# Start of each layer: sharing the sum of squares and the inverse root between ScalarE and VectorE, moved weight splits, and extra matmuls that keep TensorE busy

A Trainium2 kernel in raw Bass, reviewed for correctness before it was run.

## The reference

~~~python
import math
import jax
import jax.numpy as jnp
from jax import lax
import numpy as np
D_MODEL = 2048
BATCH = 1
SEQ = 512
DEPTH = 2
D_MIX = D_MODEL
N_GROUPS = 4
GROUP_W = D_MIX // N_GROUPS
ROPE_THETA = 500000.0
NORM_EPS = 1e-6
Q_BLOCK = 128
RW_HEAD = 64
RW_HEADS = GROUP_W // RW_HEAD
RW_DECAY_LORA = 32
RW_A_LORA = 32
RW_V_LORA = 32
RW_GN_EPS = 64e-5
RW_COLS = 3 * GROUP_W + RW_DECAY_LORA + RW_A_LORA
ML_HEADS = 4
ML_HEAD = GROUP_W // ML_HEADS
ML_CONV = 4
ML_CHUNK = 64
ML_COLS = 4 * GROUP_W + 2 * ML_HEADS
MLA_HEADS = 4
MLA_V = GROUP_W // MLA_HEADS
MLA_NOPE = 128
MLA_ROPE = 64
MLA_QK = MLA_NOPE + MLA_ROPE
MLA_Q_LORA = 384
MLA_KV_LORA = 256
MLA_COLS = MLA_Q_LORA + MLA_KV_LORA + MLA_ROPE
DA_HEADS = 4
DA_V = GROUP_W // DA_HEADS
DA_QK = DA_V // 2
DA_ROT = DA_QK // 4
DA_COLS = 3 * GROUP_W
IN_WIDTHS = (D_MIX, RW_COLS, ML_COLS, MLA_COLS, DA_COLS)
N_IN = sum(IN_WIDTHS)
kernel_name = 'hybrid_rwkv7_mlstm_mla_diffattn_parallel_heads'
def _split(a, widths):
    idx = [int(i) for i in np.cumsum(widths)[:-1]]
    return jnp.split(a, idx, axis=-1)
def rms_norm(x, g, eps=NORM_EPS):
    xf = x.astype(jnp.float32)
    return xf * lax.rsqrt(jnp.mean(xf * xf, -1, keepdims=True) + eps) * g.astype(jnp.float32)
def rope_tables(T, rot_dim):
    inv = ROPE_THETA ** (-jnp.arange(0, rot_dim, 2, dtype=jnp.float32) / rot_dim)
    ang = jnp.arange(T, dtype=jnp.float32)[:, None] * inv[None, :]
    return jnp.cos(ang), jnp.sin(ang)
def apply_rope(x, cos, sin):
    half = x.shape[-1] // 2
    extra = x.ndim - 3
    c = cos.reshape((cos.shape[0],) + (1,) * extra + (half,))
    s = sin.reshape((sin.shape[0],) + (1,) * extra + (half,))
    x1, x2 = x[..., :half], x[..., half:]
    return jnp.concatenate([x1 * c - x2 * s, x2 * c + x1 * s], axis=-1)
def _token_shift(p, mu):
    prev = jnp.pad(p, ((0, 0), (1, 0), (0, 0)))[:, :-1]
    return p + (prev - p) * mu
def _causal_dwconv(x, w, b):
    K, C = w.shape
    out = lax.conv_general_dilated(x, w.astype(x.dtype)[:, None, :], window_strides=(1,),
                                   padding=[(K - 1, 0)], dimension_numbers=('NWC', 'WIO', 'NWC'),
                                   feature_group_count=C)
    return out + b.astype(x.dtype)
def causal_attention_blocks(q, k, v, coeffs, scale):
    B, T, H, M, dk = q.shape
    nb = T // Q_BLOCK
    qb = jnp.moveaxis(q.astype(jnp.float32).reshape(B, nb, Q_BLOCK, H, M, dk), 1, 0)
    kf = k.astype(jnp.float32)
    vf = v.astype(jnp.float32)
    kpos = jnp.arange(T)
    neg = jnp.finfo(jnp.float32).min
    def one_block(args):
        q_blk, start = args
        qpos = start + jnp.arange(Q_BLOCK)
        s = jnp.einsum('bqhmd,bkhmd->bhmqk', q_blk, kf) * scale
        s = jnp.where(kpos[None, :] <= qpos[:, None], s, neg)
        p = jax.nn.softmax(s, axis=-1)
        attn = jnp.einsum('m,bhmqk->bhqk', coeffs, p)
        return jnp.einsum('bhqk,bkhv->bqhv', attn, vf)
    out = lax.map(one_block, (qb, jnp.arange(nb) * Q_BLOCK))
    return jnp.moveaxis(out, 0, 1).reshape(B, T, H, v.shape[-1])
def _group_norm(y, w, b, eps):
    H, N = y.shape[-2:]
    mu = jnp.mean(y, -1, keepdims=True)
    var = jnp.mean(jnp.square(y - mu), -1, keepdims=True)
    return (y - mu) * lax.rsqrt(var + eps) * w.reshape(H, N) + b.reshape(H, N)
def _wkv7_scan(r, w, k, v, kk, a):
    B, T, H, N = r.shape
    def step(S, inp):
        r_t, w_t, k_t, v_t, kk_t, a_t = inp
        sa = jnp.einsum('bhvk,bhk->bhv', S, -kk_t)
        S = S * w_t[:, :, None, :] + sa[..., None] * (kk_t * a_t)[:, :, None, :] + v_t[..., None] * k_t[:, :, None, :]
        return S, jnp.einsum('bhvk,bhk->bhv', S, r_t)
    xs = tuple(jnp.moveaxis(t, 1, 0) for t in (r, w, k, v, kk, a))
    _, y = lax.scan(step, jnp.zeros((B, H, N, N), jnp.float32), xs)
    return jnp.moveaxis(y, 0, 1)
def rwkv7_group(p, v_first, mu, w0, w_up, a0, a_up, v_res, k_k, k_a, r_k, ln_w, ln_b):
    B, T, _ = p.shape
    p = _token_shift(p.astype(jnp.float32), mu)
    r, k, v, wd, ad = _split(p, (GROUP_W, GROUP_W, GROUP_W, RW_DECAY_LORA, RW_A_LORA))
    decay = jnp.exp(-jnp.exp(-jax.nn.softplus(-(w0 + jnp.tanh(wd) @ w_up)) - 0.5))
    a = jax.nn.sigmoid(a0 + ad @ a_up)
    if v_res is None:
        v_first = v
    else:
        v0, v_dn, v_up = v_res
        v = v + (v_first - v) * jax.nn.sigmoid(v0 + (v @ v_dn) @ v_up)
    def hd(t):
        return t.reshape(B, T, RW_HEADS, RW_HEAD)
    kk = hd(k * k_k)
    kk = kk / jnp.maximum(jnp.sqrt(jnp.sum(kk * kk, -1, keepdims=True)), 1e-12)
    k = k * (1.0 + (a - 1.0) * k_a)
    r, k, v, decay, a = hd(r), hd(k), hd(v), hd(decay), hd(a)
    y = _wkv7_scan(r, decay, k, v, kk, a)
    y = _group_norm(y, ln_w, ln_b, RW_GN_EPS) + jnp.sum(r * k * r_k, -1, keepdims=True) * v
    return y.reshape(B, T, GROUP_W), v_first
def _mlstm_chunkwise(q, k, v, i_pre, log_f):
    B, H, T, dk = q.shape
    dv = v.shape[-1]
    L = ML_CHUNK
    NC = T // L
    q = q.reshape(B, H, NC, L, dk)
    k = k.reshape(B, H, NC, L, dk)
    v = v.reshape(B, H, NC, L, dv)
    ig = i_pre.reshape(B, H, NC, L)
    b = jnp.cumsum(log_f.reshape(B, H, NC, L), axis=-1)
    b_last = b[..., -1]
    g = b_last[..., None] - b + ig
    g_max = jnp.max(g, axis=-1)
    wgt = jnp.exp(g - g_max[..., None])
    C_chunk = jnp.einsum('bhcs,bhcsv,bhcsk->bhcvk', wgt, v, k)
    n_chunk = jnp.einsum('bhcs,bhcsk->bhck', wgt, k)
    def step(carry, inp):
        C, n, m = carry
        bl, gm, Cc, nc = inp
        m_new = jnp.maximum(bl + m, gm)
        a_old = jnp.exp(bl + m - m_new)
        a_new = jnp.exp(gm - m_new)
        C_new = a_old[..., None, None] * C + a_new[..., None, None] * Cc
        n_new = a_old[..., None] * n + a_new[..., None] * nc
        return (C_new, n_new, m_new), (C, n, m)
    init = (jnp.zeros((B, H, dv, dk), jnp.float32), jnp.zeros((B, H, dk), jnp.float32),
            jnp.zeros((B, H), jnp.float32))
    xs = (jnp.moveaxis(b_last, 2, 0), jnp.moveaxis(g_max, 2, 0),
          jnp.moveaxis(C_chunk, 2, 0), jnp.moveaxis(n_chunk, 2, 0))
    _, (C_prev, n_prev, m_prev) = lax.scan(step, init, xs)
    C_prev = jnp.moveaxis(C_prev, 0, 2)
    n_prev = jnp.moveaxis(n_prev, 0, 2)
    m_prev = jnp.moveaxis(m_prev, 0, 2)
    mask = jnp.tril(jnp.ones((L, L), dtype=bool))
    D = b[..., :, None] - b[..., None, :] + ig[..., None, :]
    D = jnp.where(mask, D, -jnp.inf)
    inter_log = b + m_prev[..., None]
    m_j = jnp.maximum(inter_log, jnp.max(D, axis=-1))
    s = jnp.einsum('bhcjd,bhcsd->bhcjs', q, k) * jnp.exp(D - m_j[..., None])
    inter_w = jnp.exp(inter_log - m_j)
    num = jnp.einsum('bhcjs,bhcsv->bhcjv', s, v) + inter_w[..., None] * jnp.einsum('bhcvk,bhcjk->bhcjv', C_prev, q)
    den = jnp.sum(s, axis=-1) + inter_w * jnp.einsum('bhck,bhcjk->bhcj', n_prev, q)
    h = num / jnp.maximum(jnp.abs(den), jnp.exp(-m_j))[..., None]
    return h.reshape(B, H, T, dv)
def mlstm_group(p, conv_w, conv_b, i_b, f_b, norm_g):
    B, T, _ = p.shape
    qk, v, o, ig, fg = _split(p.astype(jnp.float32), (2 * GROUP_W, GROUP_W, GROUP_W, ML_HEADS, ML_HEADS))
    qk = jax.nn.silu(_causal_dwconv(qk, conv_w, conv_b))
    q, k = _split(qk, (GROUP_W, GROUP_W))
    def hd(t):
        return t.reshape(B, T, ML_HEADS, ML_HEAD).transpose(0, 2, 1, 3)
    i_pre = jnp.transpose(ig + i_b, (0, 2, 1))
    log_f = jnp.transpose(jax.nn.log_sigmoid(fg + f_b), (0, 2, 1))
    h = _mlstm_chunkwise(hd(q), hd(k) * ML_HEAD ** -0.5, hd(v), i_pre, log_f)
    h = rms_norm(h.transpose(0, 2, 1, 3), norm_g.reshape(ML_HEADS, ML_HEAD))
    h = jax.nn.sigmoid(o).reshape(B, T, ML_HEADS, ML_HEAD) * h
    return h.reshape(B, T, GROUP_W)
def mla_group(p, cos, sin, q_norm_g, kv_norm_g, w_q_b, w_kv_b, q_g, k_g):
    B, T, _ = p.shape
    q_lat, kv_lat, k_pe = _split(p.astype(jnp.float32), (MLA_Q_LORA, MLA_KV_LORA, MLA_ROPE))
    q = (rms_norm(q_lat, q_norm_g) @ w_q_b).reshape(B, T, MLA_HEADS, MLA_QK)
    kv = (rms_norm(kv_lat, kv_norm_g) @ w_kv_b).reshape(B, T, MLA_HEADS, MLA_NOPE + MLA_V)
    k_nope, v = kv[..., :MLA_NOPE], kv[..., MLA_NOPE:]
    k = jnp.concatenate([k_nope, jnp.broadcast_to(k_pe[:, :, None, :], (B, T, MLA_HEADS, MLA_ROPE))], -1)
    q = rms_norm(q, q_g)
    k = rms_norm(k, k_g)
    q = jnp.concatenate([q[..., :MLA_NOPE], apply_rope(q[..., MLA_NOPE:], cos, sin)], -1)
    k = jnp.concatenate([k[..., :MLA_NOPE], apply_rope(k[..., MLA_NOPE:], cos, sin)], -1)
    o = causal_attention_blocks(q[:, :, :, None, :], k[:, :, :, None, :], v,
                                jnp.ones((1,), jnp.float32), MLA_QK ** -0.5)
    return o.reshape(B, T, GROUP_W)
def diff_attn_group(p, layer, cos, sin, q_g, k_g, lq1, lk1, lq2, lk2, sub_g):
    B, T, _ = p.shape
    q, k, v = _split(p.astype(jnp.float32), (GROUP_W, GROUP_W, GROUP_W))
    q = rms_norm(q.reshape(B, T, DA_HEADS, 2, DA_QK), q_g)
    k = rms_norm(k.reshape(B, T, DA_HEADS, 2, DA_QK), k_g)
    q = jnp.concatenate([apply_rope(q[..., :DA_ROT], cos, sin), q[..., DA_ROT:]], -1)
    k = jnp.concatenate([apply_rope(k[..., :DA_ROT], cos, sin), k[..., DA_ROT:]], -1)
    v = v.reshape(B, T, DA_HEADS, DA_V)
    lam_init = 0.8 - 0.6 * math.exp(-0.3 * layer)
    lam = (jnp.exp(jnp.sum(lq1.astype(jnp.float32) * lk1.astype(jnp.float32)))
           - jnp.exp(jnp.sum(lq2.astype(jnp.float32) * lk2.astype(jnp.float32))) + lam_init)
    coeffs = jnp.stack([jnp.ones((), jnp.float32), -lam])
    o = causal_attention_blocks(q, k, v, coeffs, DA_QK ** -0.5)
    o = rms_norm(o, sub_g) * (1.0 - lam_init)
    return o.reshape(B, T, GROUP_W)
def setup_inputs(seed: int = 0) -> dict:
    key = jax.random.key(seed)
    ks = iter(jax.random.split(key, 48))
    f32 = jnp.float32
    L = DEPTH
    G = GROUP_W
    def nrm(shape, scale):
        return scale * jax.random.normal(next(ks), shape, f32)
    def gain(shape):
        return 1.0 + nrm(shape, 0.02)
    return {
        'x': jax.random.normal(next(ks), (BATCH, SEQ, D_MODEL), f32),
        'norm_g': gain((L, D_MODEL)),
        'w_in': nrm((L, D_MODEL, N_IN), D_MODEL ** -0.5),
        'w_out': nrm((L, D_MIX, D_MODEL), D_MIX ** -0.5),
        'branch_beta': gain((L, N_GROUPS)),
        'rw_mu': jax.random.uniform(next(ks), (L, RW_COLS), f32),
        'rw_w0': jax.random.uniform(next(ks), (L, G), f32, -6.0, 1.0),
        'rw_w_up': nrm((L, RW_DECAY_LORA, G), 0.1 * RW_DECAY_LORA ** -0.5),
        'rw_a0': nrm((L, G), 0.1),
        'rw_a_up': nrm((L, RW_A_LORA, G), 0.1 * RW_A_LORA ** -0.5),
        'rw_v0': 1.0 + nrm((L - 1, G), 0.1),
        'rw_v_dn': nrm((L - 1, G, RW_V_LORA), G ** -0.5),
        'rw_v_up': nrm((L - 1, RW_V_LORA, G), 0.1 * RW_V_LORA ** -0.5),
        'rw_k_k': 0.85 + nrm((L, G), 0.05),
        'rw_k_a': 1.0 + nrm((L, G), 0.05),
        'rw_r_k': nrm((L, RW_HEADS, RW_HEAD), 0.1),
        'rw_ln_w': gain((L, G)),
        'rw_ln_b': nrm((L, G), 0.02),
        'ml_conv_w': nrm((L, ML_CONV, 2 * G), ML_CONV ** -0.5),
        'ml_conv_b': nrm((L, 2 * G), 0.02),
        'ml_i_b': nrm((L, ML_HEADS), 0.1),
        'ml_f_b': jax.random.uniform(next(ks), (L, ML_HEADS), f32, 3.0, 6.0),
        'ml_norm_g': gain((L, G)),
        'mla_q_norm_g': gain((L, MLA_Q_LORA)),
        'mla_kv_norm_g': gain((L, MLA_KV_LORA)),
        'mla_w_q_b': nrm((L, MLA_Q_LORA, MLA_HEADS * MLA_QK), MLA_Q_LORA ** -0.5),
        'mla_w_kv_b': nrm((L, MLA_KV_LORA, MLA_HEADS * (MLA_NOPE + MLA_V)), MLA_KV_LORA ** -0.5),
        'mla_q_g': gain((L, MLA_QK)),
        'mla_k_g': gain((L, MLA_QK)),
        'da_q_g': gain((L, DA_QK)),
        'da_k_g': gain((L, DA_QK)),
        'da_lq1': nrm((L, DA_QK), 0.1),
        'da_lk1': nrm((L, DA_QK), 0.1),
        'da_lq2': nrm((L, DA_QK), 0.1),
        'da_lk2': nrm((L, DA_QK), 0.1),
        'da_sub_g': gain((L, DA_V)),
    }
def reference(x, norm_g, w_in, w_out, branch_beta, rw_mu, rw_w0, rw_w_up, rw_a0, rw_a_up,
              rw_v0, rw_v_dn, rw_v_up, rw_k_k, rw_k_a, rw_r_k, rw_ln_w, rw_ln_b,
              ml_conv_w, ml_conv_b, ml_i_b, ml_f_b, ml_norm_g,
              mla_q_norm_g, mla_kv_norm_g, mla_w_q_b, mla_w_kv_b, mla_q_g, mla_k_g,
              da_q_g, da_k_g, da_lq1, da_lk1, da_lq2, da_lk2, da_sub_g):
    T = x.shape[1]
    cos_mla, sin_mla = rope_tables(T, MLA_ROPE)
    cos_da, sin_da = rope_tables(T, DA_ROT)
    v_first = None
    for l in range(DEPTH):
        h = rms_norm(x, norm_g[l]).astype(x.dtype)
        p = h @ w_in[l]
        z, p_rw, p_ml, p_mla, p_da = _split(p, IN_WIDTHS)
        v_res = None if l == 0 else (rw_v0[l - 1], rw_v_dn[l - 1], rw_v_up[l - 1])
        y_rw, v_first = rwkv7_group(p_rw, v_first, rw_mu[l], rw_w0[l], rw_w_up[l], rw_a0[l], rw_a_up[l],
                                    v_res, rw_k_k[l], rw_k_a[l], rw_r_k[l], rw_ln_w[l], rw_ln_b[l])
        y_ml = mlstm_group(p_ml, ml_conv_w[l], ml_conv_b[l], ml_i_b[l], ml_f_b[l], ml_norm_g[l])
        y_mla = mla_group(p_mla, cos_mla, sin_mla, mla_q_norm_g[l], mla_kv_norm_g[l],
                          mla_w_q_b[l], mla_w_kv_b[l], mla_q_g[l], mla_k_g[l])
        y_da = diff_attn_group(p_da, l, cos_da, sin_da, da_q_g[l], da_k_g[l],
                               da_lq1[l], da_lk1[l], da_lq2[l], da_lk2[l], da_sub_g[l])
        beta = branch_beta[l].astype(jnp.float32)
        y = jnp.concatenate([beta[0] * y_rw, beta[1] * y_ml, beta[2] * y_mla, beta[3] * y_da], axis=-1)
        y = y * jax.nn.silu(z.astype(jnp.float32))
        x = x + (y.astype(x.dtype) @ w_out[l]).astype(x.dtype)
    return x
_drawn_inputs = setup_inputs
def setup_inputs(seed=0):
    import zlib
    import numpy as np
    out = dict(_drawn_inputs(seed))
    spreads = {}
    factors = {'branch_beta': 5.024,
     'rw_w_up': 8.0,
     'rw_a0': 3.418,
     'rw_a_up': 3.329,
     'rw_v0': 5.938,
     'rw_v_dn': 7.558,
     'rw_v_up': 7.674,
     'rw_k_k': 3.189,
     'rw_k_a': 2.733,
     'rw_ln_w': 7.123,
     'rw_ln_b': 6.92,
     'ml_conv_b': 8.0,
     'ml_i_b': 64.0,
     'ml_norm_g': 8.0,
     'mla_q_norm_g': 8.0,
     'mla_kv_norm_g': 8.0,
     'mla_q_g': 8.0,
     'mla_k_g': 8.0,
     'da_q_g': 8.0,
     'da_k_g': 8.0,
     'da_lk1': 4.793,
     'da_lq2': 3.487,
     'da_sub_g': 8.0}
    for name, (base, spread) in spreads.items():
        noise = np.random.default_rng([zlib.crc32(name.encode()), seed]).standard_normal(out[name].shape)
        drawn = base * np.exp(spread * noise) if base else spread * noise
        out[name] = jnp.asarray(drawn.astype(out[name].dtype))
    for name, factor in factors.items():
        out[name] = (out[name] * factor).astype(out[name].dtype)
    return out
~~~

## The kernel before

This version passed the check below.

Parts that the change does not touch are left out, as marked.

~~~python
from contextlib import ExitStack
import math
import numpy as np
import concourse.bass as bass
from concourse import mybir
BF16 = mybir.dt.bfloat16
F32 = mybir.dt.float32
F32R = mybir.dt.float32r
ALU = mybir.AluOpType
ACT = mybir.ActivationFunctionType
AX = mybir.AxisListType.X
P = 128
D, T, DEPTH = 2048, 512, 2
NT = T // P
KT = D // P
G = 512
EPS = 1e-6
GN_EPS = 64e-5
HEADS = 4
RW_CHUNK = 64
NCH = T // RW_CHUNK
LEVELS = (2, 4, 8, 16, 32)
MASKED = -1e30
VAR_MIN = 1e-36
Z0 = 0
RW0 = D
RW_COLS = 3 * G + 64
# ... lines 28 to 30 left out
N_IN = DA0 + 3 * G
LANE = 32
PIECES = (
# ... lines 34 to 45 left out
NG = len(PIECES)
TOKEN_MAJOR = (G_MLV, G_DAV)
KV1, KPE_LORA, GATES = (4 * G_MISC + j for j in range(3))
STEPS = NG * KT
EARLY_K = 12
OUT_PARTS = ((0, EARLY_K), (EARLY_K, KT))
OUT = [(4 * q + c, c, k, k == k0, k == k1 - 1) for q, (k0, k1) in enumerate(OUT_PARTS) for c in range(4) for k in range(k0, k1)]
TAIL = 4 * (len(OUT_PARTS) - 1)
TAIL_K = KT - EARLY_K
EARLY = sum(q < TAIL for q, *_ in OUT)
ALL_STEPS = STEPS + len(OUT)
HI_FIRST, HI_LAST = 2 * KT, STEPS + EARLY + 4
N_RAW, N_SPLIT = 6, 4
SPLIT_AHEAD = STEPS + EARLY + 2
LOADED_AHEAD = SPLIT_AHEAD + N_RAW
STORE_LATER = KT + N_RAW + N_SPLIT - 3
Y_LOADS = STEPS - KT + 3 + N_RAW + N_SPLIT
def tiles_of(g):
    return 3 if g == G_MISC else 4
ROWS_OF_MEAN = (slice(0, 3), slice(3, 4))
PROJ_TILES = [(n, m) for n in range(STEPS) for m in range(tiles_of(n // KT))]
OUT_TILES = [(n, m) for n in range(STEPS, STEPS + EARLY) for m in range(4)]
FILL = dict(
    begin=4, la_first=36, la_sums=18, la_v=4, la_heads=(7, 7, 7, 7), la_qk=(18, 11, 13, 11),
    la_probs=(13, 13, 13, 13), la_turned=(3, 3, 3, 3), la_gate=(4, 4, 4, 4),
    rw_first=8, rw_lora=(13, 11, 11, 11), rw_factors=(26, 28, 28, 28), rw_turned=(5, 5, 5, 5),
    rw_gram=(4, 4, 4, 4), rw_x=(2, 2, 2, 2), rw_level=(1, 1, 1, 1), rw_step=(1, 1, 1, 1), rw_levels=(1, 1, 1, 1),
    rw_pu=(2, 2, 2, 2), rw_local=(4, 4, 4, 4), rw_outer=(1, 1, 1, 1), rw_state=(1, 1, 1, 1), rw_state_last=(0, 0, 0, 0),
    rw_carried=(3, 3, 3, 3), rw_gate=(13, 14, 13, 12),
    ml_first=25, ml_qk=(19, 6, 13, 13), ml_s=(8, 8, 8, 8), ml_h=(3, 3, 3, 3), ml_gate=(0, 0, 9, 0), ml_rest=(22, 15, 6, 12),
    da_first=20, da_sums=(14, 10, 10, 10), da_scores=(7, 7, 7, 7), da_half=(14, 16, 16, 16), da_turned=(3, 3, 3, 3),
    da_osq=(3, 4, 3, 3), da_gate=(9, 8, 9, 10))
COLS, _at = {}, 0
for _name, _n in (("rw_mu", 13), ("rw_w0", 4), ("rw_a0", 4), ("rw_v0", 4), ("rw_k_k", 4), ("rw_k_a", 4),
                  ("rw_r_k", 4), ("rw_ln_w", 4), ("rw_ln_b", 4), ("ml_conv_w", 32), ("ml_conv_b", 8),
                  ("ml_norm_g", 4), ("mla_q_norm_g", 3), ("mla_kv_norm_g", 2), ("mla_q_g", 2),
                  ("mla_k_g", 2), ("da_q_g", 1), ("da_k_g", 1), ("da_q_g_swapped", 1), ("da_k_g_swapped", 1), ("da_sub_g", 1), ("norm_g", 16),
                  ("gate_bias", 1), ("lambdas", 4)):
    COLS[_name] = _at
    _at += _n
N_PAR = _at
CONST = {}
# ... lines 88 to 96 left out
N_CONST = _at
ALWAYS = CONST["mask_b"][0]
RW_CONST = (ALWAYS, CONST["neg"][0])
LA_CONST = (CONST["rot_mla"][0], CONST["cos_da"][0])
DA_CONST = (CONST["cos_da"][0], CONST["late"][0])
ML_CONST = (CONST["late"][0], N_CONST)
SWAPPED = np.concatenate([np.arange(8, 16), np.arange(0, 8), np.arange(16, 64)])
def constants():
# ... lines 105 to 112 left out
    put("eps", np.tile(np.array([[EPS, GN_EPS]]), (P, 1)))
# ... lines 114 to 120 left out
    put("reset", np.tile((np.arange(T) % RW_CHUNK != 0) * 1.0, (P, 1)))
# ... lines 122 to 151 left out
def parameters(given):
    table = np.zeros((P, DEPTH, N_PAR + 4), np.float32)
    def put(name, layer, values, at=0):
        first = COLS[name]
        table[at:at + values.shape[1], layer, first:first + values.shape[0]] = values.T
# ... lines 157 to 177 left out
LATER_LAYERS = dict(FILL, rw_first=14, rw_lora=(7, *FILL["rw_lora"][1:]))
# ... lines 179 to 241 left out
PLANS = (planned(FILL), planned(LATER_LAYERS))
# ... lines 243 to 248 left out
def build(nc, a, out):
    with ExitStack() as ctx:
        def sb(name, shape, dt=F32):
            return ctx.enter_context(nc.sbuf_tensor(name, shape, dt))
        def sem(name):
            return ctx.enter_context(nc.semaphore(name))
# ... lines 255 to 267 left out
        ARENA = 24528
# ... lines 269 to 288 left out
        ps_proj = ctx.enter_context(nc.psum_tensor("ps_proj", [P, 4, 512], F32))
        ps = ctx.enter_context(nc.psum_tensor("ps", [P, 4, 512], F32))
        p_dram = nc.dram_tensor("projected", (4 * NG, P, T), F32, kind="Internal").ap()
        y_hi_dram = nc.dram_tensor("gated_hi", (EARLY_K, P, T), F32, kind="Internal").ap()
        y_lo_dram = nc.dram_tensor("gated_lo", (EARLY_K, P, T), F32, kind="Internal").ap()
        rows_dram = nc.dram_tensor("gate_rows", (HEADS, 2, T), F32, kind="Internal").ap()
# ... lines 295 to 380 left out
        cos_da, sin_da = const("cos_da", da_const, DA_CONST[0]), const("sin_da", da_const, DA_CONST[0])
        da_in = rg(2, T)
        da_v = rg(NT, G)
        da_sq, da_g = rg(2, T), rg(2, T)
        da_rs_at = rg.at
        da_rskq = rg(T + 2 * NT)
        da_rsk, da_rq = carve(da_rs_at, T), carve(da_rs_at + T, 2 * NT)
        da_p_at = rg.at
        da_p = rg(4, T)
        da_qk = carve(da_p_at, 2, T)
        da_sw = stage[:, 0:2, :]
        da_a = rg(NT, T)
        da_pt = rg(NT, T)
        da_o, da_osq, da_ors = da_rsk, rg(T), rg(T)
        da_z, da_yo, da_e = rg(T), rg(T), rg(T)
        da_mx, da_sum = rg(4), rg(8)
        da_p_first = da_pt[:, 0:2, :].rearrange("p a (b c) -> p (a b) c", b=2)
        x_junk = da_pt[:, 0:2, :].rearrange("p a b -> p (a b)")
        assert rg.at <= ARENA - NT * D, rg.at
        rg = Region()
        above_rw = Region(ml_early)
        ml_const = above_rw(ML_CONST[1] - ML_CONST[0])
        ml_lanes = above_rw(2, T)
        ml_gt, ml_sg = ml_lanes[:, 0, :], ml_lanes[:, 1, :]
        ml_rows = above_rw(2, T)
        ml_in = rg(2, T + 3)
        ml_acc = rg(2, T)
        ml_sil = rg(2, T)
        ml_v = rg(NT, G)
        ml_ucol = rg(NT, 4)
        ml_mn = rg(2, 2, T)
        ml_w = rg(NT, T)
        ml_sum = ml_w[:, 0, :]
        ml_s = rg(NT, T)
        ml_h, ml_den, ml_sq = rg(T), rg(T), rg(T)
        ml_o, ml_oe, ml_rs = rg(T), rg(T), rg(T)
        ml_z, ml_yo, ml_e = rg(T), rg(T), rg(T)
# ... lines 418 to 575 left out
        for layer in range(DEPTH + 1):
# ... lines 577 to 585 left out
            with nc.Block() as block:
                @block.sync
                def _(sp):
# ... lines 589 to 593 left out
                    if not tail:
                        for i in range(NT):
                            sp.dma_start(x_tok[:, i, :], a["x"][0, i * P:(i + 1) * P, :]).then_inc(s_x_loaded[i], 16)
                    for at_all in range(tail_base + LOADED_AHEAD if tail else 0, loaded_to):
                        n = at_all % ALL_STEPS
# ... lines 599 to 603 left out
                        if 0 <= part < 4 and early == 0:
                            ks = slice(3 * part, 3 * part + 3)
                            sp.wait_ge(s_split_used, base + STEPS - KT + 3 * part + 3)
                            if part == 0:
                                sp.wait_ge(s_y_kept, 32 * EARLY_K)
# ... lines 609 to 621 left out
                def _(pool):
                    for at_all in range(tail_base + SPLIT_AHEAD if tail else 0, split_to):
                        pool.wait_ge(s_raw_loaded[at_all % N_RAW], raw_target[at_all])
                        if at_all >= N_SPLIT:
                            pool.wait_ge(s_split_used, at_all - N_SPLIT + 1)
                        of, n = divmod(at_all, ALL_STEPS)
                        width = widths[at_all]
# ... lines 629 to 642 left out
                def _(pe):
                    mm, turn = nc.tensor.matmul, nc.tensor.transpose
                    def project(n, m):
                        g, k = divmod(n, KT)
                        if m == 0:
                            pe.wait_ge(s_raw_split, base + n + 1)
                            if g == 0:
                                pe.wait_ge(s_h_hi_ready, k + 1)
# ... lines 651 to 684 left out
                    def out_early(n, i):
                        q, c, k, first, _ = OUT[n - STEPS]
                        if i == 0:
                            pe.wait_ge(s_raw_split, base + n + 1)
                            if c == 0:
                                pe.wait_ge(s_y_loaded[k // 3], 32)
                        if first:
                            if q:
                                pe.wait_ge(s_out_added, tail * 16 + 4 * (q - 1) + i + 1)
                            elif i == 0:
                                pe.wait_ge(s_proj_copied, tiles_before(NG))
# ... lines 696 to 711 left out
                                out_product(n, i, (ps, ps_proj)[c % 2])
                    if not body:
                        return
                    if tail:
                        pe.wait_ge(s_out_added, 12)
                    else:
                        pe.wait_ge(s_setup, 16)
                    for i in range(NT):
                        if not tail:
                            pe.wait_ge(s_x_loaded[i], 16)
                        for k in range(4):
                            last = turn(ps[:, k, i * P:(i + 1) * P], x_tok[:, i, k * P:(k + 1) * P], ident)
                            if i == NT - 1:
                                last.then_inc(s_x_turned, 1)
                    for n, tiles in enumerate(ROWS_OF_MEAN):
                        pe.wait_ge(s_rs_diag, n + 1)
                        mm(ps_proj[:, n, tiles.start * P:tiles.stop * P], ones, rs_diag[:, tiles, :],
                           start=True, stop=True).then_inc(s_rs_mm, 1)
                    pe.wait_ge(s_rs_ready, 2)
                    for k in range(4, KT):
                        pe.wait_ge(s_h_scaled, k - 3)
                        for i in range(NT):
                            last = turn(ps[:, k % 4, i * P:(i + 1) * P], x_tok[:, i, k * P:(k + 1) * P], ident)
                        last.then_inc(s_x_turned, 1)
                        fill("begin", 0, k)
                    fill("to_misc")
                    fill("la_first")
                    pe.wait_ge(s_h_split, KT)
                    pe.wait_ge(s_la_squared, 1)
                    for j in range(3):
                        mm(ps[:, 0, :], ones, la_sq[:, j, :], start=(j == 0), stop=(j == 2))
                    for j in range(2):
                        mm(ps[:, 1, :], ones, la_sq[:, 3 + j, :], start=(j == 0), stop=(j == 1))
                    for half in (slice(0, 64), slice(64, P)):
                        last = mm(ps[half, 2, :], rot_mla[half, :], la_peg[half, :], start=True, stop=True)
                    last.then_inc(s_la_sums, 1)
                    pe.wait_ge(s_lam_ready, 1)
# ... lines 749 to 1062 left out
                def _(act):
# ... lines 1064 to 1068 left out
                    def evacuate(g, m):
                        if m < tiles_of(g) - 1:
                            act.wait_ge(s_proj_done, tiles_before(g) - g + m + 1)
                        else:
                            act.wait_ge(s_split_used, base + KT * (g + 1))
                        if g == G_DAV:
                            nc.scalar.activation(da_v[:, m, :], ps_proj[:, m, :], ACT.Copy).then_inc(s_proj_copied, 1)
                            return
                        if g:
                            act.wait_ge(s_stored[m], 16 * (g - (m == 3 and g > G_MISC)))
                        rows = 2 * LANE if g == G_MISC and m == 2 else P
                        nc.scalar.activation(stage[0:rows, m, :], ps_proj[0:rows, m, :], ACT.Copy).then_inc(s_proj_copied, 1)
                    def high_part(at_all):
                        act.wait_ge(s_raw_loaded[at_all % N_RAW], raw_target[at_all])
                        if at_all >= N_SPLIT:
                            act.wait_ge(s_split_used, at_all - N_SPLIT + 1)
                        width = widths[at_all]
                        nc.scalar.activation(w_hi[:, at_all % N_SPLIT, 0:width], raw[:, at_all % N_RAW, 0:width], ACT.Copy
# ... lines 1087 to 1098 left out
                    def tanh_z(n, z, e):
                        act.wait_ge(s_z_loaded, 16 * (n + 1))
                        if n % 4 and n < EARLY_K:
                            act.wait_ge(s_y_kept, 32 * n)
                        nc.scalar.activation(e, z, ACT.Tanh, scale=0.5).then_inc(s_z_tanh, 1)
                    def keep_y(n, tile, yo, z, e):
                        act.wait_ge(s_y_ready, n + 1)
                        if n % 4 < 3:
                            load_z(tile + 1, z)
                        if 8 <= n < 12:
                            nc.scalar.activation(e.bitcast(F32R), yo, ACT.Copy).then_inc(s_y_high, 1)
                        act.wait_ge(s_y_halves, n + 1)
                        act.dma_start(y_hi_dram[tile], e).then_inc(s_y_kept, 16)
# ... lines 1112 to 1121 left out
                    squares = [0]
                    def square_x(i, c, n):
                        squares[0] += 1
                        nc.scalar.activation(x_junk[:, 0:n], x_tok[:, i, c * n:(c + 1) * n], ACT.Square,
                                             accum_out=ms_parts[:, i, c:c + 1]).then_inc(s_x_squared, 1)
                        act.wait_ge(s_x_squared, squares[0])
                    def root_of_mean(n, tiles):
                        act.wait_ge(s_x_squares, n + 1)
                        nc.scalar.activation(rs_x[:, tiles], ms[:, tiles], ACT.Sqrt, scale=1.0 / D, bias=EPS).then_inc(s_x_mean, 1)
                    def copy_mean(n, tiles):
                        cols = slice(tiles.start * P, tiles.stop * P)
                        act.wait_ge(s_rs_mm, n + 1)
                        nc.scalar.activation(rs_b[:, cols], ps_proj[:, n, cols], ACT.Copy).then_inc(s_rs_ready, 1)
                    def keep_x(c, tiles=slice(0, NT)):
                        act.wait_ge(s_out_added, 4 * c + tiles.stop)
                        act.dma_start(x_dram[:, tiles, c * G:(c + 1) * G], x_tok[:, tiles, c * G:(c + 1) * G]
                                      ).then_inc(s_out_kept, 16)
                    if not tail:
                        act.wait_ge(s_x_loaded[0], 16)
                        for half in range(2):
                            square_x(0, half, D // 2)
                    if body:
                        act.wait_ge(s_setup, 16)
                        link(nc.scalar.activation(table_set, eps_col, ACT.Sqrt))
                    if tail:
                        for n in range(HI_LAST, ALL_STEPS):
                            high_part(tail_base + n)
                            q, c, _, _, last_k = OUT[n - STEPS]
                            if last_k and c:
                                keep_x(c - 1)
                                if body:
                                    for i in range(NT):
                                        square_x(i, c - 1, G)
                    if not body:
                        for i in range(NT):
                            keep_x(3, slice(i, i + 1))
                        act.wait_ge(s_out_kept, 16 * (4 * (DEPTH - 1) + 7))
                        return
                    for n, tiles in enumerate(ROWS_OF_MEAN):
                        if tail and n:
                            for m in range(N_SPLIT):
                                high_part(base + m)
                        for i in range(tiles.start, tiles.stop):
                            if tail:
                                act.wait_ge(s_out_added, 12 + i + 1)
                                square_x(i, 3, G)
                            elif i:
                                act.wait_ge(s_x_loaded[i], 16)
                                for half in range(2):
                                    square_x(i, half, D // 2)
                        root_of_mean(n, tiles)
                    if not tail:
                        high_part(base)
                    for n, tiles in enumerate(ROWS_OF_MEAN):
                        copy_mean(n, tiles)
                    for k in range(KT):
                        if tail and k == N_SPLIT:
                            keep_x(3)
                        act.wait_ge(s_h_scaled, k + 1)
                        nc.scalar.activation(h_hi[:, k, :], h_whole[:, k % 4, :], ACT.Copy).then_inc(s_h_hi_ready, 1)
                        if not tail and k + 1 < N_SPLIT:
                            high_part(base + k + 1)
                        if k > 3:
                            fill("begin", 0, k)
                    act.dma_start(la_const, a["const"][:, LA_CONST[0]:LA_CONST[1]]).then_inc(s_la_loaded, 16)
                    for k in range(3):
                        by_head = a["mla_w_q_b"][layer, k * P:(k + 1) * P, :].rearrange("p (h c) -> p h c", h=HEADS)
                        act.dma_start(la_wq[:, k, :].rearrange("p (h c) -> p h c", h=HEADS), by_head[:, :, 0:P]).then_inc(s_la_loaded, 16)
                        act.dma_start(la_wq_pe[:, k, :].rearrange("p (h c) -> p h c", h=HEADS), by_head[:, :, P:192]).then_inc(s_la_loaded, 16)
                    act.dma_start(la_wkv, a["mla_w_kv_b"][layer].rearrange("(k p) n -> p k n", p=P)).then_inc(s_la_loaded, 16)
                    fill("to_misc")
                    wait_stored(G_MISC)
                    act.dma_start(la_in[:, 0:4, :], p_dram[4 * G_LAT:4 * G_LAT + 4].rearrange("j p t -> p j t")).then_inc(s_la_loaded, 16)
                    act.dma_start(la_in[:, 4, :], p_dram[KV1]).then_inc(s_la_loaded, 16)
# ... lines 1196 to 1200 left out
                    link(nc.scalar.activation(la_rs[:, 1, :], ps[:, 1, :], ACT.Ln, scale=1.0 / 256, bias=EPS))
                    nc.scalar.activation(la_rs, la_rs, ACT.Exp, scale=-0.5).then_inc(s_la_rs_ready, 1)
                    act.wait_ge(s_da_lam_mm, 1)
                    nc.scalar.activation(lam2, ps[:, 3, 0:2], ACT.Exp).then_inc(s_da_lam_exp, 1)
                    fill("la_sums")
                    if tail:
                        act.wait_ge(s_out_kept, 16 * 4 * layer)
                    for i in range(NT):
                        act.wait_ge(s_la_v_mm, i + 1)
                        nc.scalar.activation(la_v[:, i, :], ps[:, i, :], ACT.Copy).then_inc(s_la_v_copied, 1)
                    fill("la_v")
                    def copy_turned(n, pt, name):
                        act.wait_ge(s_probs_turned, n + 1)
                        for j in range(NT):
                            nc.scalar.activation(pt[:, j, j * P:T], ps[:, j, j * P:T], ACT.Copy).then_inc(s_probs_t_copied, 1)
                        fill(name, n % HEADS)
                    for h in range(HEADS):
# ... lines 1218 to 1223 left out
                        if h % 2 == 0:
                            link(nc.scalar.activation(la_qp, ps[:, 1, :], ACT.Copy, scale=col("mla_q_g", 1)))
                        nc.scalar.activation(la_k, ps[:, 2, :], ACT.Copy, scale=col("mla_k_g")).then_inc(s_la_heads_copied, 1)
                        fill("la_heads", h)
                        act.wait_ge(s_la_sums, h + 2)
                        link(nc.scalar.activation(la_rsk, ps[:, 0, :], ACT.Ln, scale=1.0 / 192, bias=EPS))
                        link(nc.scalar.activation(la_rq, ps[:, 3, 0:NT], ACT.Ln, bias=192 * EPS))
                        nc.scalar.activation(la_rskq, la_rskq, ACT.Exp, scale=-0.5).then_inc(s_la_rs_ready, 1)
                        fill("la_qk", h)
                        act.wait_ge(s_row_max, h + 1)
                        for i in range(NT):
                            nc.scalar.activation(la_p[:, i, 0:(i + 1) * P], ps[:, i, 0:(i + 1) * P], ACT.Exp, scale=la_rq[:, i:i + 1], bias=la_mx[:, i:i + 1], accum_out=la_sum[:, i:i + 1]).then_inc(s_probs_exp, 1)
                        fill("la_probs", h)
                        if h:
# ... lines 1238 to 1247 left out
                    act.dma_start(rw_const, a["const"][:, RW_CONST[0]:RW_CONST[1]]).then_inc(s_rw_first_loaded, 16)
                    act.dma_start(rw_wup[0:32, :], a["rw_w_up"][layer]).then_inc(s_rw_first_loaded, 16)
                    act.dma_start(rw_wup[32:64, :], a["rw_a_up"][layer]).then_inc(s_rw_first_loaded, 16)
                    if mixes_v:
                        act.dma_start(rw_vup[64:96, :], a["rw_v_up"][layer - 1]).then_inc(s_rw_first_loaded, 16)
                        act.dma_start(rw_vdn, a["rw_v_dn"][layer - 1].rearrange("(k p) r -> p k r", p=P)).then_inc(s_rw_first_loaded, 16)
                    act.dma_start(ml_const, a["const"][:, ML_CONST[0]:ML_CONST[1]]).then_inc(s_ml_gate_loaded, 16)
                    act.wait_ge(s_ml_gate_cleared, 1)
# ... lines 1256 to 1277 left out
                    for hp in range(4):
# ... lines 1279 to 1290 left out
                        link(nc.scalar.activation(rw_nr, ps[:, 3, :], ACT.Ln))
                        nc.scalar.activation(rw_nr, rw_nr, ACT.Exp, scale=-0.5).then_inc(s_rw_kk_root, 1)
                        act.wait_ge(s_rw_decay, hp + 1)
                        if hp:
                            act.wait_ge(s_y_kept, 32 * (4 + hp))
                        link(nc.scalar.activation(rw_w, rw_c, ACT.Exp))
                        link(nc.scalar.activation(rw_wm, rw_cm, ACT.Exp))
                        nc.scalar.activation(rw_wi, rw_c, ACT.Exp, scale=-1.0).then_inc(s_rw_decay_exp, 1)
                        fill("rw_factors", hp)
                        act.wait_ge(s_rw_turned, hp + 1)
# ... lines 1301 to 1305 left out
                        link(nc.scalar.activation(rw_abv[0:64, :, 1, 0:64], turned_ar[64:P, :, 1, :], ACT.Copy))
                        nc.scalar.activation(rw_abv[64:P, :, 1, 0:64], turned_ar[0:64, :, 1, :], ACT.Copy).then_inc(s_rw_turned_copied, 1)
                        nc.scalar.activation(rw_bnT, ps[:, 1, :].rearrange("p (i c) -> p i c", i=NT), ACT.Copy).then_inc(s_rw_turned_copied, 1)
                        nc.scalar.activation(rw_ktT, ps[:, 2, :].rearrange("p (i c) -> p i c", i=NT), ACT.Copy).then_inc(s_rw_turned_copied, 1)
                        fill("rw_turned", hp)
                        fill("rw_gram", hp)
                        act.wait_ge(s_rw_xt_turned, hp + 1)
                        for h in range(2):
                            nc.scalar.activation(rw_x[:, 4 * h:4 * h + 4, :], ps[:, h, 0:256].rearrange("p (i c) -> p i c", i=NT), ACT.Copy).then_inc(s_rw_x_ready, 1)
                        act.wait_ge(s_rw_x_first, hp + 1)
                        for h in range(2):
                            nc.scalar.activation(rw_abv[:, :, h, 64:P], ps[:, 2 + h, 256 * h:256 * h + 256].rearrange("p (i c) -> p i c", i=NT), ACT.Copy).then_inc(s_rw_x_ready, 1)
                        nc.scalar.activation(rw_xt[:, 4:8, :], ps[:, 3, 0:256].rearrange("p (i c) -> p i c", i=NT), ACT.Copy).then_inc(s_rw_x_ready, 1)
                        fill("rw_x", hp)
                        n_levels = len(LEVELS)
                        for lv in range(n_levels):
                            if lv:
                                act.wait_ge(s_rw_xt_mm, n_levels * hp + lv)
                                xt = rw_xt.rearrange("p (h i) c -> p h (i c)", h=2)
                                nc.scalar.activation(xt, ps[:, 2:4, 0:256], ACT.Copy).then_inc(s_rw_xt_stepped, 1)
                            fill("rw_level", hp, lv)
                            if lv < n_levels - 1:
                                fill("rw_step", hp, lv)
                        fill("rw_levels", hp)
                        act.wait_ge(s_rw_pu_mm, hp + 1)
                        nc.scalar.activation(rw_pu[:, 0:4, :], ps[:, 0, :].rearrange("p (i c) -> p i c", i=NT), ACT.Copy).then_inc(s_rw_pu_ready, 1)
                        fill("rw_pu", hp)
                        fill("rw_outer", hp)
                        act.wait_ge(s_rw_local, hp + 1)
                        for q in range(2):
                            nc.scalar.activation(rw_st[:, 1 + q:NCH + 1:2, :], ps[:, q, :].rearrange("p (i s c) -> p i s c", i=NT, s=2)[:, :, 1, :], ACT.Copy).then_inc(s_rw_h_copied, 1)
                        fill("rw_local", hp)
                        for c in range(1, NCH - 1):
# ... lines 1339 to 1365 left out
                    def gate_of_convolution(h):
                        act.wait_ge(s_ml_conv, h + 1)
                        if h < HEADS - 1:
                            load_ml_qk(h + 1)
                        nc.scalar.activation(ml_sil, ml_acc, ACT.Tanh, scale=0.5).then_inc(s_ml_conv_tanh, 1)
                    load_ml_qk(0)
                    act.wait_ge(s_ml_rows_stored, 16)
                    load_ml_rows(0)
                    load_ml_o(0)
                    for h in range(HEADS):
# ... lines 1376 to 1378 left out
                        act.wait_ge(s_ml_o_loaded, 16 * (h + 1))
                        nc.scalar.activation(ml_oe, ml_o, ACT.Tanh, scale=0.5).then_inc(s_ml_o_tanh, 1)
                        if h < HEADS - 1:
                            act.wait_ge(s_ml_o_tanh, h + 1)
# ... lines 1383 to 1389 left out
                        for i in range(NT):
                            nc.scalar.activation(ml_w[:, i, i * P:T], ml_w[:, i, i * P:T], ACT.Exp, scale=-1.0).then_inc(s_ml_w_exp, 1)
                        fill("ml_s", h)
                        if h == 0:
# ... lines 1394 to 1400 left out
                        act.wait_ge(s_ml_den_mm, h + 1)
                        nc.scalar.activation(ml_den, ps[:, 1, :], ACT.Square, scale=EPS ** 0.5).then_inc(s_ml_squares, 1)
                        fill("ml_gate", h)
                        load_ln()
                        act.wait_ge(s_ml_h_var, h + 1)
                        link(nc.scalar.activation(ml_rs, ml_den, ACT.Ln, bias=VAR_MIN))
                        nc.scalar.activation(ml_rs, ml_rs, ACT.Exp, scale=-0.5).then_inc(s_ml_h_rs, 1)
                        if h < HEADS - 1:
                            gate_of_convolution(h + 1)
# ... lines 1410 to 1420 left out
                    def square_qk(h):
                        act.wait_ge(s_da_loaded, 32 * (h + 1))
                        link(nc.scalar.activation(da_sq, da_in, ACT.Square))
                        link(nc.scalar.activation(da_g[:, 0, :], da_in[:, 0, :], ACT.Copy, scale=col("da_q_g")))
                        nc.scalar.activation(da_g[:, 1, :], da_in[:, 1, :], ACT.Copy, scale=col("da_k_g")).then_inc(s_da_squared, 1)
                        if h < HEADS - 1:
                            act.wait_ge(s_da_squared, h + 1)
# ... lines 1428 to 1439 left out
                    for h in range(HEADS):
                        act.wait_ge(s_da_sums, h + 1)
                        link(nc.scalar.activation(da_rsk, ps[:, 1, :], ACT.Ln, scale=1.0 / 64, bias=EPS))
                        link(nc.scalar.activation(da_rq, ps[:, 0, 0:2 * NT], ACT.Ln, bias=64 * EPS))
                        nc.scalar.activation(da_rskq, da_rskq, ACT.Exp, scale=-0.5).then_inc(s_da_rs_ready, 1)
                        if h == 0:
                            fill("da_sums", h)
                        for half in range(2):
# ... lines 1448 to 1450 left out
                            for b in range(4):
                                i = 2 * half + b // 2
                                nc.scalar.activation((da_p_first, da_p)[half][:, b, 0:(i + 1) * P], ps[:, b, 0:(i + 1) * P], ACT.Exp, scale=da_rq[:, 4 * half + b:4 * half + b + 1], bias=da_mx[:, b:b + 1], accum_out=da_sum[:, 4 * half + b:4 * half + b + 1]).then_inc(s_da_probs_exp, 1)
                        if h < HEADS - 1:
                            load_da_swapped(h + 1)
# ... lines 1456 to 1472 left out
                def _(dve):
# ... lines 1474 to 1479 left out
                    MUL, ADD, SUB, MAX, MIN = ALU.mult, ALU.add, ALU.subtract, ALU.max, ALU.min
# ... lines 1481 to 1496 left out
                    def add_tile(q, i, bank):
                        if i < 3:
                            dve.wait_ge(s_out_done, (3 * (q - TAIL) if q >= TAIL else 12 * tail + 3 * q) + i + 1)
                        else:
                            dve.wait_ge(s_split_used, (tail_base if q >= TAIL else base) + out_end(q))
                        part = x_tok[:, i, (q % 4) * G:(q % 4 + 1) * G]
                        v.tensor_tensor(part, part, bank[:, i, :], ADD).then_inc(s_out_added, 1)
                    if not tail:
                        dve.wait_ge(s_setup, 16)
                        v.tensor_copy(mask_ident, ident).then_inc(s_masks_ready, 1)
                        dve.wait_ge(s_params_loaded, 32)
                        v.tensor_copy(neg, neg_f32).then_inc(s_masks_ready, 1)
                        dve.wait_ge(s_masks_ready, 2)
                    if body:
                        dve.wait_ge(s_params_loaded, 32)
                        v.tensor_copy(par[:], par_all[:, layer, :]).then_inc(s_par_ready, 1)
                        dve.wait_ge(s_par_ready, 1)
                        v.tensor_tensor(lam_prod[0:64, :], lam4[0:64, 0:4:2], lam4[0:64, 1:4:2], MUL).then_inc(s_lam_ready, 1)
                        for dst, name in ((half_w0, "rw_w0"), (half_a0, "rw_a0"), (half_v0, "rw_v0"),
                                          (half_ka, "rw_k_a"), (half_ml_g, "ml_norm_g")):
                            link(v.tensor_scalar(dst, par[:, COLS[name]:COLS[name] + 4], 0.5, None, MUL))
                        link(v.tensor_scalar(half_beta, beta, 0.5, None, MUL))
                        link(v.tensor_scalar(one_m_half_ka, half_ka, -1.0, 1.0, MUL, ADD))
                        lam_init = 0.8 - 0.6 * math.exp(-0.3 * layer)
                        link(v.tensor_scalar(sub_gain, col("da_sub_g"), 1.0 - lam_init, None, MUL))
                    def inverse_root(n, tiles):
                        n_tiles = tiles.stop - tiles.start
                        dve.wait_ge(s_x_squared, 12 + tiles.stop if tail else 2 * tiles.stop)
                        v.tensor_reduce(ms[:, tiles], ms_parts[:, tiles, 0:pieces_of_x], AX, ADD).then_inc(s_x_squares, 1)
                        dve.wait_ge(s_x_mean, n + 1)
                        link(v.reciprocal(rs_x[:, tiles], rs_x[:, tiles]))
                        v.tensor_tensor(rs_diag[:, tiles, :], ident[:, None, :].to_broadcast([P, n_tiles, P]), rs_x[:, tiles, None].to_broadcast([P, n_tiles, P]), MUL).then_inc(s_rs_diag, 1)
                    if tail:
                        for c in range(3):
                            for i in range(NT):
                                add_tile(TAIL + c, i, (ps, ps_proj)[c % 2])
                    for n, tiles in enumerate(ROWS_OF_MEAN):
                        if tail:
                            for i in range(tiles.start, tiles.stop):
                                add_tile(TAIL + 3, i, ps_proj)
                        if body:
                            inverse_root(n, tiles)
                    if not body:
                        return
                    def scale_h(k):
                        dve.wait_ge(s_x_turned, k + 1)
                        if k >= 4:
                            dve.wait_ge(s_h_split, k - 3)
                        v.scalar_tensor_tensor(out=h_whole[:, k % 4, :], in0=ps[:, k % 4, :], scalar=col("norm_g", k), in1=rs_b, op0=MUL, op1=MUL).then_inc(s_h_scaled, 1)
                    dve.wait_ge(s_rs_ready, 2)
                    scale_h(0)
                    for k in range(KT):
                        if k + 1 < KT:
                            scale_h(k + 1)
                        dve.wait_ge(s_h_hi_ready, k + 1)
                        v.tensor_tensor(h_lo[:, k, :], h_whole[:, k % 4, :], h_hi[:, k, :].bitcast(F32), SUB).then_inc(s_h_split, 1)
                    dve.wait_ge(s_la_loaded, 16 * 12)
                    link(v.tensor_tensor(la_sq, la_in, la_in, MUL))
                    v.tensor_scalar(la_peg, la_pe, col("mla_k_g", 1), None, MUL).then_inc(s_la_squared, 1)
# ... lines 1556 to 1837 left out
_INS = ["x", "w_in", "w_out", "rw_w_up", "rw_a_up", "rw_v_dn", "rw_v_up", "mla_w_q_b", "mla_w_kv_b"]
_OUT = ((1, T, D), "float32")
def kernel(**inputs):
# ... lines 1841 to 1847 left out
    for name, a in given.items():
        arrays[f"in_{name}_dram"] = a
        args[name] = nc.dram_tensor(f"in_{name}_dram", a.shape, mybir.dt.from_np(a.dtype), kind="ExternalInput").ap()
    out = nc.dram_tensor("out_0_dram", _OUT[0], mybir.dt.from_np(np.dtype(_OUT[1])), kind="ExternalOutput").ap()
# ... lines 1852 to 1855 left out
~~~

## The change

The change shortens the RMS-norm phase that opens each layer. In layer 0 VectorE now squares the upper half of each token tile while ScalarE squares the lower half. For the last token tile ScalarE builds the diagonal of inverse roots straight after VectorE's reciprocal. Half of the early high-part splits move behind the mean copies in later layers, and small identity matmuls follow each mean matmul so that TensorE's clock stays up until the projections start.

~~~diff
--- before.py
+++ after.py
@@ -62,8 +62,9 @@
 Y_LOADS = STEPS - KT + 3 + N_RAW + N_SPLIT
 def tiles_of(g):
     return 3 if g == G_MISC else 4
 ROWS_OF_MEAN = (slice(0, 3), slice(3, 4))
+WARM = ((3, 5), (7, 8))
 PROJ_TILES = [(n, m) for n in range(STEPS) for m in range(tiles_of(n // KT))]
 OUT_TILES = [(n, m) for n in range(STEPS, STEPS + EARLY) for m in range(4)]
 FILL = dict(
     begin=4, la_first=36, la_sums=18, la_v=4, la_heads=(7, 7, 7, 7), la_qk=(18, 11, 13, 11),
@@ -395,8 +396,9 @@
         da_z, da_yo, da_e = rg(T), rg(T), rg(T)
         da_mx, da_sum = rg(4), rg(8)
         da_p_first = da_pt[:, 0:2, :].rearrange("p a (b c) -> p (a b) c", b=2)
         x_junk = da_pt[:, 0:2, :].rearrange("p a b -> p (a b)")
+        x_junk_dve = da_pt[:, 2:4, :].rearrange("p a b -> p (a b)")
         assert rg.at <= ARENA - NT * D, rg.at
         rg = Region()
         above_rw = Region(ml_early)
         ml_const = above_rw(ML_CONST[1] - ML_CONST[0])
@@ -726,8 +728,10 @@
                     for n, tiles in enumerate(ROWS_OF_MEAN):
                         pe.wait_ge(s_rs_diag, n + 1)
                         mm(ps_proj[:, n, tiles.start * P:tiles.stop * P], ones, rs_diag[:, tiles, :],
                            start=True, stop=True).then_inc(s_rs_mm, 1)
+                        for _ in range(WARM[min(layer, 1)][n]):
+                            mm(ps_proj[:, 3, 0:P], ident, ident, start=True, stop=True)
                     pe.wait_ge(s_rs_ready, 2)
                     for k in range(4, KT):
                         pe.wait_ge(s_h_scaled, k - 3)
                         for i in range(NT):
@@ -1137,10 +1141,9 @@
                         act.dma_start(x_dram[:, tiles, c * G:(c + 1) * G], x_tok[:, tiles, c * G:(c + 1) * G]
                                       ).then_inc(s_out_kept, 16)
                     if not tail:
                         act.wait_ge(s_x_loaded[0], 16)
-                        for half in range(2):
-                            square_x(0, half, D // 2)
+                        square_x(0, 0, D // 2)
                     if body:
                         act.wait_ge(s_setup, 16)
                         link(nc.scalar.activation(table_set, eps_col, ACT.Sqrt))
                     if tail:
@@ -1158,23 +1161,28 @@
                         act.wait_ge(s_out_kept, 16 * (4 * (DEPTH - 1) + 7))
                         return
                     for n, tiles in enumerate(ROWS_OF_MEAN):
                         if tail and n:
-                            for m in range(N_SPLIT):
+                            for m in range(N_SPLIT // 2):
                                 high_part(base + m)
                         for i in range(tiles.start, tiles.stop):
                             if tail:
                                 act.wait_ge(s_out_added, 12 + i + 1)
                                 square_x(i, 3, G)
                             elif i:
                                 act.wait_ge(s_x_loaded[i], 16)
-                                for half in range(2):
-                                    square_x(i, half, D // 2)
+                                square_x(i, 0, D // 2)
                         root_of_mean(n, tiles)
+                        if n:
+                            act.wait_ge(s_x_squares, 3)
+                            nc.scalar.activation(rs_diag[:, NT - 1, :], ident, ACT.Copy, scale=rs_x[:, NT - 1:NT]).then_inc(s_rs_diag, 1)
                     if not tail:
                         high_part(base)
                     for n, tiles in enumerate(ROWS_OF_MEAN):
                         copy_mean(n, tiles)
+                    if tail:
+                        for m in range(N_SPLIT // 2, N_SPLIT):
+                            high_part(base + m)
                     for k in range(KT):
                         if tail and k == N_SPLIT:
                             keep_x(3)
                         act.wait_ge(s_h_scaled, k + 1)
@@ -1520,11 +1528,14 @@
                         lam_init = 0.8 - 0.6 * math.exp(-0.3 * layer)
                         link(v.tensor_scalar(sub_gain, col("da_sub_g"), 1.0 - lam_init, None, MUL))
                     def inverse_root(n, tiles):
                         n_tiles = tiles.stop - tiles.start
-                        dve.wait_ge(s_x_squared, 12 + tiles.stop if tail else 2 * tiles.stop)
+                        dve.wait_ge(s_x_squared, 12 + tiles.stop if tail else tiles.stop)
                         v.tensor_reduce(ms[:, tiles], ms_parts[:, tiles, 0:pieces_of_x], AX, ADD).then_inc(s_x_squares, 1)
                         dve.wait_ge(s_x_mean, n + 1)
+                        if n:
+                            v.reciprocal(rs_x[:, tiles], rs_x[:, tiles]).then_inc(s_x_squares, 1)
+                            return
                         link(v.reciprocal(rs_x[:, tiles], rs_x[:, tiles]))
                         v.tensor_tensor(rs_diag[:, tiles, :], ident[:, None, :].to_broadcast([P, n_tiles, P]), rs_x[:, tiles, None].to_broadcast([P, n_tiles, P]), MUL).then_inc(s_rs_diag, 1)
                     if tail:
                         for c in range(3):
@@ -1533,8 +1544,14 @@
                     for n, tiles in enumerate(ROWS_OF_MEAN):
                         if tail:
                             for i in range(tiles.start, tiles.stop):
                                 add_tile(TAIL + 3, i, ps_proj)
+                        else:
+                            for i in range(tiles.start, tiles.stop):
+                                dve.wait_ge(s_x_loaded[i], 16)
+                                upper = x_tok[:, i, D // 2:D]
+                                link(v.scalar_tensor_tensor(out=x_junk_dve, in0=upper, scalar=1.0, in1=upper, op0=MUL, op1=MUL,
+                                                            accum_out=ms_parts[:, i, 1:2]))
                         if body:
                             inverse_root(n, tiles)
                     if not body:
                         return
~~~

## The check

The check is the build for the chip, then a run in the instruction-level simulator with its race detector on. The run must end, and the outputs must be finite and agree with the reference within bounds. The ways it can end:

A. it passes
B. a data race: two accesses to the same memory (SBUF, PSUM or DRAM) that nothing orders, a PSUM bank conflict among them
C. a semaphore race: a wait that different increments can meet, or an increment or clear that is not ordered with a wait and can change what the wait sees
D. deadlock or hang: instructions wait on each other for ever, whether the build finds the cycle, the simulator stops, or the run times out
E. NaN or inf turns up in an output or on the way
F. wrong values: finite, but they differ from the reference by more than the check allows
G. a read of memory that was never written or still holds another tile's data, or an access out of bounds
H. the build refuses the kernel: no space, an operand or instruction that the hardware rules do not allow, or a check of the builder such as low-precision accumulation
I. the chip stops the program with an error

## The review, before the run

**Warm-up matmuls and PSUM bank 3 of `ps_proj` (highest risk).** After each mean matmul TensorE now runs `mm(ps_proj[:, 3, 0:P], ident, ident, start=True, stop=True)`. It does so `WARM[min(layer, 1)][n]` times: 3 and 5 in layer 0, 7 and 8 in layer 1. These matmuls have no wait of their own. For n = 0 the only gate is `pe.wait_ge(s_rs_diag, 1)`.

In layer 0 nothing else uses that bank yet. The mean matmuls write banks 0 and 1, and `copy_mean` reads only those. The first projection into bank 3 follows on the same engine.

In layer 1 the block first finishes layer 0's output product. The calls `add_tile(TAIL + c, i, (ps, ps_proj)[c % 2])` and `add_tile(TAIL + 3, i, ps_proj)` show that column block 3 lies in `ps_proj`, with token tile i in bank i. Bank 3 therefore holds the product for token tile 3. VectorE's order is:

1. n = 0: add tiles 0, 1 and 2 (`s_out_added` reaches 15), then `inverse_root(0)`, whose last instruction raises `s_rs_diag` to 1.
2. n = 1: `add_tile(TAIL + 3, 3, ps_proj)`, which reads all of `ps_proj[:, 3, :]` and raises `s_out_added` to 16.

TensorE waited only for `s_out_added` ≥ 12 and then `s_rs_diag` ≥ 1. Both hold before step 2. The seven matmuls may thus overwrite columns 0:128 of bank 3 before VectorE reads them, or while it does.

The wait inside `add_tile` for i = 3 is on `s_split_used`. It orders the read after the product but does not hold back the later TensorE writes. The mean matmul over 384 columns delays the warm-up by roughly the length of a 512-column add, which is timing and not order. An overlap is also a same-bank, same-quadrant TensorE/VectorE access, which the Trainium skill's PSUM page calls a collision.

The older code was safe. Its n = 0 matmul wrote only bank 0, and its n = 1 matmul waited for `s_rs_diag` ≥ 2, which follows the add of tile 3. The n = 1 warm-ups are safe for the same reason.

**`s_rs_diag` with two producers.** VectorE gives the first increment and ScalarE the second. ScalarE waits for `s_x_squares` ≥ 3, which VectorE raises after its own `s_rs_diag` increment, so the order holds.

**`s_x_squares`.** VectorE gives it the n = 0 reduce, the n = 1 reduce and the n = 1 reciprocal. ScalarE waits 1, 2, 3. The third needs `s_x_mean` ≥ 2, which `root_of_mean(1)` gives first, so there is no cycle.

**`s_x_squared`.** Layer 0 now has one ScalarE square per tile, matching waits of 3 and 4. Layer 1 keeps 12 plus tiles.

**`ms_parts`.** In layer 0 ScalarE fills column 0 and VectorE column 1. The VectorE write is linked before the reduce, and each tile is behind `s_x_loaded[i]`.

**`rs_diag[:, NT - 1, :]`.** ScalarE writes it while TensorE may read tiles 0:3. The ranges are disjoint, and the reader of tile 3 waits for 2. The scale `rs_x[:, NT - 1:NT]` is ordered by `s_x_squares`.

**`x_junk_dve`.** `da_pt[:, 2:4, :]` gives 1024 columns, equal to D // 2, and is disjoint from `x_junk`. Later loads into the arena follow `s_h_scaled`. An overlap with a hidden buffer cannot be excluded from the shown code but is unlikely.

**Moved high parts.** Steps base to base + 3 are each still split once. The largest wait is `s_split_used` ≥ base, already met by the finished tail, so nothing hangs.

**Layouts and numerics.** The fp32 identity product fits its bank. The squares keep their precision.

Least trusted: the n = 0 warm-ups in layer 1. The unordered pair is there whatever the simulated timing, so the race detector should report it before values are compared.

A 8%, B 82%, C 3%, D 1%, E 1%, F 3%, G 1%, H 1%, I 0%.

Forecast: B.

## The result

The version failed with a data race.

~~~text
PsumBankConflict: PSUM bank conflict (core 0): PE WRITE(ps_proj) and the earlier DVE READ(ps_proj) both use PSUM bank 3, partitions 0-31, and nothing orders them: the earlier instruction is DVE instruction #718 and engine PE is only synchronized with DVE instructions through #717. Two engines may not access one 2048-byte PSUM bank within the same 32-partition quadrant at the same time, reads included and whether or not their bytes overlap (here partitions 0-127 on DVE and 0-127 on PE): the bank is one single-ported RAM per partition and the hardware does not arbitrate. On trn2 the NEFF runs to completion and NRT reports TRAINIUM_NC_ERROR_TYPE_PSUM_COLLISION (NRT_EXEC_COMPLETED_WITH_ERR, code 1004), a colliding read can return corrupted data and a colliding Activation or DVE write is mostly dropped; measured for every pairing of a PE write, an Activation read or write and a DVE read or write in one block, clean across quadrants and across banks. Order the two with a semaphore wait, or put them on different banks. (neuron-cc's scheduler fences such pairs, in a pass concourse does not run; Tile serializes the accesses to each PSUM bank.)
Prior Instruction I-21816 : DVE TensorTensor wait:S[split_used]>=320 out=[dt.float32@arena_set+24016:[[24528, 128], [1, 512]]] in=[dt.float32@arena_set+24016:[[24528, 128], [1, 512]], dt.float32@ps_proj_set+1536:[[2048, 128], [1, 512]]] op=AluOpType.add  update:S[out_added]++1
Current Instruction I-14078 :  PE Matmult out=[dt.float32@ps_proj_set+1536:[[2048, 128], [1, 128]]] in=[dt.float32@always_set:[[386, 128], [1, 128]], dt.float32@always_set:[[386, 128], [1, 128]]] start_tensor_calc=True stop_tensor_calc=True tile_size=(128, 128) tile_position=(0, 0) 
~~~

## The repair

A later version passed the same check. Against the failing version:

~~~diff
--- before.py
+++ after.py
@@ -724,19 +724,19 @@
                         for k in range(4):
                             last = turn(ps[:, k, i * P:(i + 1) * P], x_tok[:, i, k * P:(k + 1) * P], ident)
                             if i == NT - 1:
                                 last.then_inc(s_x_turned, 1)
                     for n, tiles in enumerate(ROWS_OF_MEAN):
                         pe.wait_ge(s_rs_diag, n + 1)
                         mm(ps_proj[:, n, tiles.start * P:tiles.stop * P], ones, rs_diag[:, tiles, :],
                            start=True, stop=True).then_inc(s_rs_mm, 1)
                         for _ in range(WARM[min(layer, 1)][n]):
-                            mm(ps_proj[:, 3, 0:P], ident, ident, start=True, stop=True)
+                            mm(ps_proj[:, 2, 0:P], ident, ident, start=True, stop=True)
                     pe.wait_ge(s_rs_ready, 2)
                     for k in range(4, KT):
                         pe.wait_ge(s_h_scaled, k - 3)
                         for i in range(NT):
                             last = turn(ps[:, k % 4, i * P:(i + 1) * P], x_tok[:, i, k * P:(k + 1) * P], ident)
                         last.then_inc(s_x_turned, 1)
                         fill("begin", 0, k)
                     fill("to_misc")
                     fill("la_first")
~~~

## Why

The fault is the new line `mm(ps_proj[:, 3, 0:P], ident, ident, start=True, stop=True)`, run in layer 1 at n = 0. Its bank still holds a product that VectorE has yet to add to `x_tok`, and nothing makes TensorE wait for that add.

**The add.** The tool's prior instruction is a VectorE add that reads `ps_proj` from element 1536, which is 3 × 512, so bank 3. Its output starts at arena element 24016. If `x_tok` fills the last NT × D elements of the arena, as `ARENA - NT * D` suggests, it starts at 24528 − 8192 = 16336. Then 16336 + 3 × 2048 + 3 × 512 = 24016, which is token tile 3, column block 3. That is `add_tile(TAIL + 3, 3, ps_proj)`. Its wait on `split_used` is the i = 3 branch of `add_tile`. The write is a 128-column matmul with the same constant as both inputs, which is the warm-up.

**VectorE's order in the n loop:**
1. n = 0 adds tiles 0, 1 and 2, then `inverse_root(0)` ends with the `rs_diag` product, which raises `s_rs_diag` to 1.
2. n = 1 adds tile 3 from bank 3, then runs the second reduce and reciprocal.

**TensorE's order.** It waits for `s_out_added` ≥ 12. At n = 0 it waits for `s_rs_diag` ≥ 1, writes the mean to bank 0, then issues seven warm-ups to bank 3. Both waits hold before step 2 starts.

Between the `rs_diag` product and the add of tile 3 the code has only a wait, and the tool shows that wait as part of the add. So #717 fits the `rs_diag` product and #718 is the add. TensorE is synchronized through #717 and no further, as the message says. A warm-up at n = 1 does not fit. Its `s_rs_diag` ≥ 2 comes from ScalarE after `s_x_squares` ≥ 3, which comes from VectorE's reciprocal, after the add.

**The repair** changes one index: the warm-ups write bank 2. That bank held tile 2's product, whose add comes before `inverse_root(0)`. The order is also carried by semaphores:
- the add of tile 2 raises `s_out_added` to 15;
- ScalarE's `square_x(2, 3, G)` waits for that;
- VectorE's reduce waits for `s_x_squared` ≥ 15, and the `rs_diag` product follows;
- TensorE waits for that product's increment.

Bank 2 is not touched by the means, which use banks 0 and 1, nor by `copy_mean`, which reads the same two. TensorE writes it next with projections, in its own order. So the repair cures the fault. Banks 0 and 1 would have been poor choices: `copy_mean` reads bank 0 without being ordered against later warm-ups, and at n = 1 the same holds for bank 1 (not run).

The split of the squares, ScalarE's diagonal for the last tile, the moved `high_part` calls and `x_junk_dve` have nothing to do with it. The repair leaves them alone and the later version passed.

The message calls the VectorE read the earlier one, so the add had come first in this simulation: the pair was reported for its missing order, not for a wrong value. Which of the seven warm-ups was reported is not settled.

## On a chip

Yes, if the timing lets the two meet. The Trainium skill's PSUM page reports measured `PSUM_COLLISION` errors (status 1004) and mostly wrong data for a VectorE read that overlaps a TensorE write in the same bank and quadrant. If, as the code allows, the warm-up came wholly first, tile 3 would get identity values in 128 columns in place of its product. Neither was run on a chip, and in the simulator the add came first.

## The review in hindsight

The review named the cause, the loop trip and the class. The deciding step was to ask what bank 3 holds when layer 1 starts, instead of treating the warm-up target as scratch. From `add_tile(TAIL + 3, i, ps_proj)` it placed tile 3's product in that bank. It then set the `s_rs_diag` increment of n = 0 beside the add of tile 3 at n = 1 and found that TensorE's last wait before the warm-ups is met by the first and does not reach the second.

Two further steps held up. It saw that the `s_split_used` wait in `add_tile` orders the read after the product but does not hold back later writes, and the tool prints that very wait on the prior instruction. It also separated the n = 0 warm-ups from the n = 1 ones, which the message bears out. Its remark that the detector should report the pair whatever the simulated timing fits the run: the pair was reported although the read came first.

The suspicion it left open, that `x_junk_dve` might overlap a hidden buffer, did not show up as a fault in the later passing run. No real flaw stands out.

## What to carry to other kernels

When dummy or warm-up instructions are added, treat their destination as a real write: find the last reader of that bank in the previous phase and the wait that puts the write after it. A wait on a partial result does not cover what the producer does after that increment, so a loop split into pieces frees its banks piece by piece. Check banks whole: the Trainium skill's PSUM page says that two engines' accesses to one bank and quadrant at the same time collide even when the columns differ. Check the steady-state trip as well as the first, since here the bank was idle in layer 0 and occupied in layer 1.
